# A change to a kernel

A Trainium2 kernel in Tile. Each change is traced through the code before it is run; then its result is given, and at the end why.

## The inputs

From the reference program:

~~~python
D_MODEL = 1024
BATCH = 1
SEQ = 256
DEPTH = 1
DEC_BATCH = 1
DEC_SEQ = 2048
PAST_LEN = 128
GRID_W = 64
WIN_ROWS = 8
WIN_COLS = 16
NA_HEADS = 8
NA_HEAD_DIM = D_MODEL // 16
NA_WIDTH = NA_HEADS * NA_HEAD_DIM
F_GROUPS = 8
F_GROUP_DIM = D_MODEL // 16
F_WIDTH = F_GROUPS * F_GROUP_DIM
MIX_WIDTH = NA_WIDTH + F_WIDTH
IN_WIDTH = 4 * NA_WIDTH + 2 * F_WIDTH
Q_BLOCK_COLS = 16
N_COL_BLOCKS = GRID_W // Q_BLOCK_COLS
K_SLAB_COLS = 2 * Q_BLOCK_COLS
RMS_EPS = 1e-6
NEG_INF = -1e30
kernel_name = 'hybrid_na_fourier_encoder'
_drawn_inputs = setup_inputs
def setup_inputs(seed: int = 0) -> dict:
    key = jax.random.key(seed)
    ks = jax.random.split(key, 12)
    f32 = jnp.float32
    nrm = lambda k, shp: jax.random.normal(k, shp, f32)
    return {
        'x_prompt': nrm(ks[0], (BATCH, SEQ, D_MODEL)),
        'x_sample': nrm(ks[1], (DEC_BATCH, DEC_SEQ, D_MODEL)),
        'w_in': nrm(ks[2], (DEPTH, D_MODEL, IN_WIDTH)) * D_MODEL ** -0.5,
        'rpb': nrm(ks[3], (DEPTH, NA_HEADS, 2 * WIN_ROWS - 1, 2 * WIN_COLS - 1)) * 0.5,
        'w_fourier': nrm(ks[4], (DEPTH, F_WIDTH, F_WIDTH)) * F_WIDTH ** -0.5,
        'b_fourier': nrm(ks[5], (DEPTH, F_WIDTH)) * 0.01,
        'g_pre': 1.0 + 0.1 * nrm(ks[6], (DEPTH, D_MODEL)),
        'g_na': 1.0 + 0.1 * nrm(ks[7], (DEPTH, NA_WIDTH)),
        'g_f': 1.0 + 0.1 * nrm(ks[8], (DEPTH, F_WIDTH)),
        'w_out': nrm(ks[9], (DEPTH, MIX_WIDTH, D_MODEL)) * MIX_WIDTH ** -0.5,
        'g_post': 1.0 + 0.1 * nrm(ks[10], (DEPTH, D_MODEL)),
    }
def setup_inputs(seed=0):
    import zlib
    import numpy as np
    out = dict(_drawn_inputs(seed))
    spreads = {}
    factors = {'b_fourier': 7.811}
    for name, (base, spread) in spreads.items():
        noise = np.random.default_rng([zlib.crc32(name.encode()), seed]).standard_normal(out[name].shape)
        drawn = base * np.exp(spread * noise) if base else spread * noise
        out[name] = __import__('jax').numpy.asarray(drawn.astype(out[name].dtype))
    for name, factor in factors.items():
        out[name] = (out[name] * factor).astype(out[name].dtype)
    return out
~~~

## The kernel

This version passes the check below. Parts that the changes do not touch are left out, as marked.

~~~python
from collections import deque
from contextlib import ExitStack
import numpy as np
import concourse.bacc as bacc
import concourse.bass as bass
import concourse.tile as tile
from concourse import mybir
from concourse.bass_utils import run_bass_kernel_spmd
F32 = mybir.dt.float32
F32R = mybir.dt.float32r
AF = mybir.ActivationFunctionType
ALU = mybir.AluOpType
PSUM = bass.MemoryType.PSUM
DRAM = bass.MemoryType.DRAM
TP, TS = 256, 2048
T = TP + TS
D = 1024
KC = 8
NA = 512
EPS = 1e-6
BIG = 1e30
NCOL = 1168
# ... lines 23 to 32 stand in the diff
WB = 2
SQ = 288
VB = 3
MAN = {mybir.EngineType.Activation, mybir.EngineType.DVE, mybir.EngineType.Pool, mybir.EngineType.SP}
def constants():
    c = {}
    c["ident"] = np.eye(128, dtype=np.float32)
    n1 = np.arange(128)
    f1 = np.zeros((128, 128))
# ... lines 42 to 48 left out
    for g in range(16):
        for kl in range(4):
            k1 = 4 * g + kl
            for k2 in range(16):
# ... lines 53 to 61 left out
                cb = 64 + ca
                r0 = (kl * 2) * 16 + n2
                r1 = (kl * 2 + 1) * 16 + n2
# ... lines 65 to 84 left out
    cs = np.zeros((128, 2, 64))
    c32 = np.zeros((128, 4, 96))
    for b in range(2):
        rows, cols = slice(64 * b, 64 * b + 64), slice(32 * b, 32 * b + 32)
        ang = 2 * np.pi * ((f[:, None] * sl[None, :]) % 64) / 64
        cs[rows, 0, cols] = np.cos(ang)
        cs[rows, 1, cols] = np.where(sl == 0, 0.0, np.sin(ang))
        for x in range(4):
            for r in range(3):
# ... lines 94 to 115 stand in the diff
def layout(inp):
    a = {}
    x = np.concatenate([inp["x_prompt"].reshape(TP, D), inp["x_sample"].reshape(TS, D)], 0)
    a["xn"] = x
    a["xt"] = x[:TP].reshape(4, 2, 32, KC, 128).transpose(1, 4, 3, 0, 2).reshape(2, 128, KC, 128)
    a["xs"] = x[TP:TP + 1024].reshape(4, 4, 2, 32, KC, 128).transpose(0, 2, 5, 4, 1, 3).reshape(8, 128, KC, 128)
    a["xm"] = np.concatenate([x[:TP].reshape(4, 2, 32, D).transpose(1, 0, 2, 3).reshape(2, 128, D),
                              x[TP:].reshape(2, 16, 2, 32, D).transpose(0, 2, 1, 3, 4).reshape(16, 128, D)])
    a["xq"] = x[TP:].reshape(2, 4, 4, 2, 32, 2, 4, 128).transpose(0, 5, 3, 7, 6, 1, 2, 4).reshape(2, 2, 2, 128, 4, 512)
    w = inp["w_in"][0].reshape(KC, 128, 6, 512)
    q, k, v, za, u, zf = [w[:, :, i] for i in range(6)]
    a["wv"] = v.reshape(2, 4, 128, 512).transpose(0, 2, 1, 3)
# ... lines 128 to 142 stand in the diff
    a["gmix"] = np.concatenate([inp["g_na"][0], inp["g_f"][0]]).reshape(8, 128).T
    a["wo"] = inp["w_out"][0].reshape(2, 4, 128, D)
    a["gpost"] = inp["g_post"][0].reshape(1, D)
    return {k: np.ascontiguousarray(v) for k, v in a.items()}
def pbc(ap, n=128):
    return bass.AP(tensor=ap.tensor, offset=ap.offset, ap=[[0, n]] + [list(d) for d in ap.ap[1:]])
def mm3(nc, out, lh, ll, rh, rl, first, last):
    nc.tensor.matmul(out, lh, rh, start=first, stop=False)
    nc.tensor.matmul(out, lh, rl, start=False, stop=False)
    nc.tensor.matmul(out, ll, rh, start=False, stop=last)
def build(tc, A, O):
    nc = tc.nc
    es = ExitStack()
    es.enter_context(tc.manual_schedule(engines={mybir.EngineType.PE}))
    cst = es.enter_context(tc.tile_pool(name="cst", bufs=1))
    dr = es.enter_context(tc.tile_pool(name="dr", bufs=1, space=DRAM))
# ... lines 159 to 165 stand in the diff
    vN, uN = [dr.tile([2, 32, 32, 512], F32, name=n) for n in ("vN", "uN")]
    sD = dr.tile([5, 128, 4, 512], F32, name="sD")
    xD = dr.tile([7, 128, 4, 512], F32, name="xD")
# ... lines 169 to 175 stand in the diff
    epst = cst.tile([128, 1], F32, name="epst")
    nc.vector.memset(epst, EPS)
    gpre = cst.tile([128, KC], F32, name="gpre")
    gmix = cst.tile([128, KC], F32, name="gmix")
    bfs = cst.tile([128, 4], F32, name="bfs")
    invt = cst.tile([128, 18], F32, name="invt")
# ... lines 182 to 188 stand in the diff
    hp = ph.enter_context(tc.tile_pool(name="hp", bufs=1))
    st = ph.enter_context(tc.tile_pool(name="st", bufs=2))
    ps = es.enter_context(tc.tile_pool(name="ps", bufs=3, space=PSUM))
    mmc = [0]
    def mmt(n):
        x = mmc[0] % 5 > 2
        mmc[0] += 1
        return ps.tile([128, n], F32, tag="t" if x else "a", name="mm", bufs=2 if x else 3)
    onesq = hp.tile([128, 128], F32, name="onesq")
    csm = hp.tile([128, 80], F32, name="csm")
    rmask = hp.tile([128, 48], F32, name="rmask")
# ... lines 200 to 202 left out
        return gp.tile(shape, dtype, tag="g", name=name)
# ... lines 204 to 211 left out
    wn = [0]
    def k8(dtype, name, shape=(128, 4, 512)):
        return hp.tile(list(shape), dtype, tag="k8", name=name, bufs=NK)
# ... lines 215 to 219 left out
    def split_w(m, src, ks=range(2)):
# ... lines 221 to 276 left out
    def spread_group(sg):
        ivp[sg] = [ps.tile([128, 512], F32, tag="b", name="iv", bufs=2) for b in range(2)]
        for b in range(2):
            spread(ivp[sg][b], 2 + 8 * sg + 4 * b, 4)
    def p_mm(m, c, kps):
# ... lines 282 to 284 left out
        for kk in range(2 * kps[0], 2 * kps[-1] + 2):
            mm3(nc, acc[m, c], xh_[:, kk], xl_[:, kk], W[m][kk][0], W[m][kk][1], kk == 0, kk == KC - 1)
    def vu_out(m, c):
# ... lines 288 to 290 left out
        nc.scalar.activation(o, acc.pop((m, c)), AF.Copy, scale=invt[:, x:x + 1])
        if s is not None:
            put_rows(m, 0, b, s, o)
# ... lines 294 to 303 stand in the diff
    VC = ((0, 0, 0, 24, 0), (1, 0, 8, 24, 0), (1, 1, 0, 8, 24), (2, 0, 24, 8, 0), (2, 1, 0, 24, 8), (3, 1, 8, 24, 0))
    def v_copy(i):
        x, b, c0, n, d0 = VC[i]
        nc.sync.dma_start(vD[x][:, d0:d0 + n], vN[b][:, c0:c0 + n])
# ... lines 308 to 332 left out
        for kh in range(2):
# ... lines 334 to 336 left out
    def n_scale(x, kh, b, ks=range(4)):
        v_ = nq[kh, b] if x is None else nq[x, kh, b]
        for k in ks if x is None else range(2):
            kk = 4 * kh + 2 * (x or 0) + k
# ... lines 341 to 361 left out
    def n_first(j):
        src = nq[((0, 0), (1, 0), (0, 0), (0, 1), "t3", (1, 0), (1, 1))[j]]
# ... lines 364 to 393 left out
    def op_split(j):
# ... lines 395 to 397 left out
        for x in range(2):
            src = r[x] if j < 2 else f_(r[x])
# ... lines 400 to 408 left out
    def vu(sg, S, hooks):
        seq = [(j, s) for j in range(3) for s in S]
# ... lines 411 to 450 left out
    def w_sums(i, last=False):
# ... lines 452 to 460 left out
    def a_split(i, j):
        x = ASRC[j]
        o = gt([128, 2, 4, 128], F32R, "wa")
        src = wr[i][x[0]][:, 4 * x[1]:4 * x[1] + 4] if type(x) is tuple else wo[i][:, x]
# ... lines 465 to 475 left out
    def b_raw(b):
        wh, wl = [gt(BS, F32R, "w" + x) for x in "hl"]
        src = wp_[b]
        if b < 12:
            nc.scalar.copy(wh, src)
            nc.vector.tensor_tensor(out=wl, in0=src, in1=wh.bitcast(F32), op=ALU.subtract)
        else:
            nc.scalar.activation(wh, src, AF.Copy, scale=-0.125)
            nc.vector.scalar_tensor_tensor(out=wl, in0=src, scalar=-0.125, in1=wh.bitcast(F32), op0=ALU.mult,
                                           op1=ALU.subtract)
# ... lines 486 to 511 stand in the diff
    nc.scalar.preload_act_table_set("natural_log_exp_and_others")
    nc.scalar.copy(warm, ones)
    f1 = st.tile([128, 128], F32, name="f1", bufs=1)
# ... lines 515 to 518 left out
    RV.extend(k8(F32, "rv") for x in range(2))
    RU.extend(k8(F32, "ru") for x in range(2))
# ... lines 521 to 532 left out
    for kp in range(4):
# ... lines 534 to 557 left out
    for kp in range(4):
# ... lines 559 to 576 left out
    for kp in range(4):
# ... lines 578 to 599 left out
    for c in range(3, 6):
# ... lines 601 to 608 left out
        if c == 4:
# ... lines 610 to 614 left out
            for k in range(KC):
                for t in range(2):
                    ts = slice(128 * t, 128 * t + 128)
# ... lines 618 to 633 left out
    for b in range(16):
        kind, blk = divmod(b, 4)
# ... lines 636 to 645 left out
        if b < 8:
            x, y = divmod(b, 2)
            n_scale(None, *divmod(x, 2)[::-1], range(2 * y, 2 * y + 2))
        elif b < 12:
# ... lines 650 to 653 left out
            op_split(b - 14)
        p = mmt(512)[:, :TP]
        wh, wl = wb.pop(b)
# ... lines 657 to 668 stand in the diff
            nc.sync.dma_start((kD if kind == 2 else qD)[blk, :, :TP], o)
    def call(f, *a):
        return lambda: f(*a)
# ... lines 672 to 681 stand in the diff
    for x in range(4, 7):
        at(3 * x - 12, n_first, x)
    for x in range(4):
# ... lines 685 to 703 left out
    for i in range(16):
        sg, pr = divmod(i, 8)
# ... lines 706 to 718 left out
        kind, blk = divmod(2 * pair(i), 4)
# ... lines 720 to 722 left out
            uu[name] = st.tile([128, 512], F32, tag="e", name=name, bufs=6)
            return uu[name]
        def dst(f, b):
# ... lines 726 to 738 stand in the diff
        def store(f):
            ts = slice(TP + 1024 * sg, TP + 1024 * sg + 1024)
            if kind < 2:
                silu_[0] = nc.scalar.activation(o[f], o[f], AF.Silu)
                nc.sync.dma_start(zD[kind, (blk + f) * 128:(blk + f) * 128 + 128, ts], o[f])
            else:
                nc.sync.dma_start((kD if kind == 2 else qD)[blk + f, :, ts], o[f])
        silu_ = [None]
        for j in range(7):
# ... lines 748 to 812 left out
            add = lambda o, u: nc.vector.tensor_tensor(out=e_(o), in0=uu[u], in1=p, op=ALU.add)
# ... lines 814 to 836 left out
    kp = es.enter_context(tc.tile_pool(name="kp", bufs=2, side="right"))
    tp = es.enter_context(tc.tile_pool(name="tp", bufs=1, side="right"))
    tp.tile([128, 8], F32, name="pad")
    jl = es.enter_context(tc.tile_pool(name="jl", bufs=3, side="right"))
# ... lines 841 to 843 left out
    ab = pf.enter_context(tc.tile_pool(name="ab", bufs=1))
    ptb = [ps.tile([128, 512], F32, tag="t", name="ptb", bufs=2) for i in range(2)]
# ... lines 846 to 848 left out
    sm = pg.enter_context(tc.tile_pool(name="smF", bufs=1))
# ... lines 850 to 860 left out
    AB = []
    for m in range(2):
        AB.append([ab.tile([128, 2, NCOL], F32R, name=f"ab{x}{m}") for x in "hl"])
    a32 = ab.tile([96, NCOL], F32R, name="a32")
    AC = [[x[:, c % 2] for x in AB[c // 2]] for c in range(4)]
    def split_ps(dh, dl, src, vec=False):
# ... lines 867 to 871 left out
        for out, cols in sts:
# ... lines 873 to 909 left out
    def pq32():
# ... lines 911 to 913 left out
        nc.scalar.copy(w32, p)
        nc.vector.tensor_tensor(out=w32[32:64], in0=p[32:64], in1=w32[32:64].bitcast(F32), op=ALU.subtract)
    for gq in range(4):
        for c in range(5):
            stage2(gq, zgs[gq], c)
        if gq == 2:
            pq(0)
# ... lines 921 to 1047 stand in the diff
        prep(g)
        prep_v(g)
    load_t(0, 1)
    wo1 = [[gt([128, 2, 512], F32R, "wo1") for c in range(4)] for n in range(2)]
    for n in range(2):
        for c in range(4):
            nc.sync.dma_start(wo1[n][c].bitcast(F32),
# ... lines 1055 to 1071 stand in the diff
        n = 386 if ti == 2 else 384
        cs = slice(384 * ti, 384 * ti + n)
        p1 = ps.tile([128, 512], F32, tag="a", name="py1")
        p2 = ps.tile([128, 512], F32, tag="b", name="py2", bufs=2)
        es_ = slice(e * 128, e * 128 + 128)
        for m, p in ((0, p1), (1, p2)):
            for c in range(2):
                mm3(nc, p[:, :n], PQ[m][0][:, c, es_], PQ[m][1][:, c, es_],
                    AB[m][0][:, c, cs], AB[m][1][:, c, cs], c == 0, m == 1 and c == 1)
# ... lines 1081 to 1083 left out
    def y_out(e, ti, p1, p2, n, f=None):
# ... lines 1085 to 1088 left out
        def comb(out, sl, op, view=None):
# ... lines 1090 to 1093 left out
        nk = 4 if ti == 2 else 6
# ... lines 1095 to 1128 left out
    for e in range(4):
        Y = sqy.tile([128, T], F32, tag="Y", name="Y", bufs=2)
        if e < 3:
# ... lines 1132 to 1141 left out
            for i in range(T // SQ if e < 2 else 1):
                ts = slice(i * SQ, i * SQ + SQ)
                if e == 0:
                    nc.scalar.activation(sqs[:, ts], Y[:, ts], AF.Square)
                elif e == 2:
                    sq = sm.tile([128, SQ], F32, tag="sqf", name="sqf", bufs=2)
                    nc.scalar.activation(sq[:, :TP], Y[:, :TP], AF.Square)
                    nc.gpsimd.tensor_tensor(out=sqs[:, :TP], in0=sqs[:, :TP], in1=sq[:, :TP], op=ALU.add)
                else:
                    sq = sm.tile([128, SQ], F32, tag="sqf", name="sqf", bufs=2)
# ... lines 1152 to 1155 left out
        py = y_mm(e, 2)
        scores(G[0])
        first_soft(G[0], lambda: y_out(e, 2, *py))
        py = y_mm(e, 0)
# ... lines 1160 to 1162 left out
        sq = sm.tile([128, SQ], F32, tag="sqf", name="sqf", bufs=2)
        y_out(e, 0, *py, lambda: (nc.scalar.copy(y0h[0], y0[:, 0]),
                                  nc.scalar.activation(sq[:, :TP], Y[:, :TP], AF.Square)))
        nc.vector.tensor_tensor(out=y0h[1], in0=y0[:, 0], in1=y0h[0].bitcast(F32), op=ALU.subtract)
        soft(G[0], 0)
        soft(G[0], 1)
        nc.sync.dma_start(y0[:, 0], yD[1, :, :, 128:256].rearrange("c p t -> p c t"))
        nc.sync.dma_start(y0[:, 1], zD[0, :, 128:256].rearrange("(c p) t -> p c t", p=128))
        scores(G[1])
# ... lines 1172 to 1178 stand in the diff
    pf.close()
    pt = ExitStack()
    jp = pt.enter_context(tc.tile_pool(name="jp", bufs=2))
    sm = pt.enter_context(tc.tile_pool(name="smA", bufs=2))
    ysq = sm.tile([128, T], F32, name="ysq", bufs=1)
    gpb = sm.tile([128, D], F32, name="gpb", bufs=1)
    V = nc.vector
    def rsq_ops(dst, ssum, n, scale):
# ... lines 1187 to 1189 left out
        V.tensor_scalar(s, ssum, -0.5 * scale, -0.5 * EPS, ALU.mult, ALU.add)
        def second():
            V.tensor_tensor(out=t, in0=y, in1=y, op=ALU.mult)
            V.tensor_tensor(out=t, in0=t, in1=s, op=ALU.mult)
            V.scalar_tensor_tensor(out=dst, in0=t, scalar=1.5, in1=y, op0=ALU.add, op1=ALU.mult)
        later.append(second)
    later = []
    def run_later():
# ... lines 1198 to 1204 stand in the diff
        d["raw"] = sm.tile([128, 4, 128], F32, tag="yr", name="yr", bufs=3)
        nc.sync.dma_start(d["raw"], yD[half, :, :, ts].rearrange("c p t -> p c t"))
        if half:
            d["z"] = sm.tile([128, 4, 128], F32, tag="yz", name="yz", bufs=1)
            nc.sync.dma_start(d["z"], zD[0, :, ts].rearrange("(c p) t -> p c t", p=128))
    def ys_mul(d):
        if d["half"]:
            nc.gpsimd.tensor_tensor(out=d["raw"], in0=d["raw"], in1=d["z"], op=ALU.mult)
# ... lines 1213 to 1222 left out
        V.tensor_tensor(out=d["l"], in0=d["raw"], in1=d["h"].bitcast(F32), op=ALU.subtract)
# ... lines 1224 to 1245 left out
    def f_evac(k):
# ... lines 1247 to 1255 left out
        else:
            V.tensor_scalar(o[:, ns], p, invf[:, t:t + 1], None, ALU.mult)
    def f_norm(ts):
        p = ps.tile([128, 18], F32, tag="c", name="pfn", bufs=1)
        for t in ts:
            nc.tensor.matmul(p[:, t:t + 1], sqs[:, t * 128:t * 128 + 128], ones, start=True, stop=True)
        ts = slice(ts[0], ts[-1] + 1)
        rsq_ops(invf[:, ts], p[:, ts], ts.stop - ts.start, 1.0 / 512)
# ... lines 1264 to 1278 stand in the diff
            else:
                V.tensor_copy(o[:z, h, :n], ptb[h][:z, :n])
        g["pt"] = g.get("pt", []) + [o]
    yt = {}
# ... lines 1283 to 1316 stand in the diff
           5: [(Y, 512, 1110)], 6: [(Y, 1110, 1708)], 7: [(Y, 1708, 2304)]}
    ftiles[0]["h"], ftiles[0]["l"] = y0h
    y_parts(ftiles[1])
    ftiles[1]["raw"], ftiles[1]["z"] = y0[:, 0], y0[:, 1]
    nc.sync.dma_start(yD[1, 3, :, TP:], Y[:, TP:])
    f_mm(0)
    transp(G[0], 0)
# ... lines 1324 to 1332 left out
    pv(G[0])
    ys_load(ftiles[2])
    prep_v(G[2])
    prep(G[4])
    for k in range(2, len(G) + 1):
        pr, i = divmod(k, 9)
# ... lines 1339 to 1353 stand in the diff
            wp = pt.enter_context(tc.tile_pool(name="wp", bufs=1, side="right"))
            WO.extend(wp.tile([128, 4, D], F32R, name="w0%d" % x) for x in range(2))
        if 24 <= k < 32:
# ... lines 1357 to 1371 left out
        if g:
# ... lines 1373 to 1380 left out
            if k in (32, 34):
                a_norm(atiles[:6] if k == 32 else atiles[6:10])
        else:
            a_mm(atiles[0], 0, range(6))
            a_norm(atiles[10:14])
        if f:
# ... lines 1387 to 1394 stand in the diff
        run_later()
        for v, x0, x1 in YSQ.get(k, []):
            nc.scalar.activation(v[:, x0:x1], v[:, x0:x1], AF.Square)
            V.tensor_tensor(out=sqs[:, x0:x1], in0=sqs[:, x0:x1], in1=v[:, x0:x1], op=ALU.add)
        if g:
            f_mm(k, range(6, 12))
        else:
            a_mm(atiles[0], 0, range(6, 12))
        if pr < 3 and i == 8:
# ... lines 1404 to 1411 stand in the diff
            f_evac(k)
        if f:
            pv(f)
        if k == 12:
            pq_.close()
        if k + 1 < len(G):
            prep_v(G[k + 1])
# ... lines 1419 to 1425 stand in the diff
            nc.sync.dma_start(d["xt"], A["xn"][d["t"] * 128:d["t"] * 128 + 128, :])
        if k == 32:
            ys_load(atiles[0])
        if k in (34, 35):
            ys_load(atiles[k - 33])
            of_load(atiles[k - 34])
        if k == 36:
            ys_split(atiles[1])
    def evac(d, p, ns, q):
        of, sa = d["of"], d["sa"]
        V.scalar_tensor_tensor(out=of[:, ns], in0=p, scalar=inva[:, d["i"]:d["i"] + 1], in1=of[:, ns],
                               op0=ALU.mult, op1=ALU.add)
# ... lines 1438 to 1485 left out
        V.tensor_tensor(out=og[:, 512:], in0=ptb[1], in1=d["of"][:, 512:], op=ALU.mult)
# ... lines 1487 to 1524 left out
def kernel(**inputs):
    arrays = {**layout({k: np.asarray(v) for k, v in inputs.items()}), **constants()}
    nc = bacc.Bacc("TRN2", target_bir_lowering=False, num_devices=1, dynamic_dma_scratch_size=1024)
    A = {k: nc.dram_tensor(k, v.shape, mybir.dt.from_np(v.dtype), kind="ExternalInput").ap()
# ... lines 1529 to 1535 left out
~~~

## The check

Each version is built for the chip and then run in the instruction-level simulator with its race detector on. The run must end, and the outputs must be finite and agree with the reference within bounds. A version can fail by a data race, a semaphore race, a deadlock, NaN or inf, wrong values, a read of memory that it has not written, or a refusal by the build. The simulator fills memory that was never written with NaN and refuses most reads of bytes that still belong to an earlier tile. Tile gives a tile its slot at its first write; tiles of one tag take their slots in the order in which the code first writes them, while other ready work may be reordered; a deadlock over slots is found when the kernel is built.

## Change 1, to the kernel above

~~~diff
--- before.py
+++ after.py
@@ -23,10 +23,11 @@
 NG = 13
 NK = 16
 BP = (3, 5)
-NR = (11, 15, 15, 12)
-K0 = (0, 4, 12, 20)
+HALF = ((0, 28), (4, 8), (12, 16), (20, 24))
 KW = (24, 32, 32, 24)
 KC0 = (0, 8, 24, 40)
+KP0 = (0, 8, 24, 32)
+ORD = ((0, 1, 2, 3, 4, 5, 6, 7, 8, 9, 10), (7, 8, 9, 10, 0, 1, 2, 3, 4, 5, 6))
 YB = 2
 NS = 2
 PB = 2
@@ -94,22 +95,23 @@
                 c32[rows, x, 32 * r + 4 * (2 * x + b)] = (-1.0) ** f
     c["cs"] = cs
     c["c32"] = c32
-    cm = np.zeros((128, 2, 40))
+    cm = np.zeros((128, 2, 32))
     cs_ = np.zeros((128, 80))
     rm = np.zeros((128, 48))
     for p in range(128):
+        half, i, qc = p // 64, p // 16 % 4, p % 16
         for b in range(2):
-            ws = min(max(32 * b + p % 32 - 8, 0), 48)
-            kc = 24 * b + np.arange(40)
+            cb = 2 * b + half
+            ws = min(max(16 * cb + qc - 8, 0), 48)
+            kc = KP0[cb] + np.arange(32)
             cm[p, b] = np.where((kc >= ws) & (kc < ws + 16), 0.0, BIG)
-        i, qc = divmod(p, 16)
         for cb, j in ((0, slice(0, 24)), (1, slice(24, 56)), (3, slice(56, 80))):
             ws = min(max(16 * cb + qc - 8, 0), 48)
             kc = KC0[cb] + np.arange(KW[cb])
             cs_[p, j] = np.where((kc >= ws) & (kc < ws + 16), 0.0, BIG)
-        for r0, j in ((max(i - 4, 0), np.arange(11)), (i, 11 + np.arange(15)), (min(i, 4), 26 + np.arange(12))):
-            rm[p, j] = np.where((j - j[0] >= r0) & (j - j[0] < r0 + 8), 0.0, BIG)
-    c["cmask"] = cm.reshape(128, 80)
+        j = np.array(ORD[half])
+        rm[p, :11] = np.where((j >= i) & (j < i + 8), 0.0, BIG)
+    c["cmask"] = cm.reshape(128, 64)
     c["csmask"] = cs_
     c["rmask"] = rm
     return {k: np.ascontiguousarray(v.astype(np.float32)) for k, v in c.items()}
@@ -128,15 +130,22 @@
     a["wu"] = u.reshape(4, 2, 128, 512).transpose(0, 2, 1, 3)
     a["wz"] = np.stack([m[:, :, h * 128:(h + 1) * 128].transpose(1, 0, 2) for m in (zf, za, k, q) for h in range(4)])
     rpb = inp["rpb"][0]
-    d = np.arange(40)[None, :] - np.arange(32)[:, None]
-    cols = np.clip(np.stack([d, d - 8]) + 15, 0, 30)
-    rows = np.arange(4)[None, :] - np.arange(4)[:, None] + 7
-    a["tp"] = rpb[:, rows[:, None, None, :, None], cols[None, :, :, None, :]].reshape(4, 2, 4, 2, 32, 4, 40) \
-        .transpose(0, 2, 4, 3, 1, 5, 6).reshape(4, 128, 640)
-    d = np.arange(32)[None, :] - np.arange(16)[:, None]
+    i, c = np.arange(4), np.arange(16)
+    rows = np.arange(4)[None, :] - i[:, None] + 7
+    tp = np.zeros((4, 2, 2, 4, 16, 2, 2, 4, 32), np.float32)
+    for b in range(2):
+        for half in range(2):
+            cb = 2 * b + half
+            cols = np.clip(KP0[cb] + np.arange(32)[None, :] - 16 * cb - c[:, None] + 15, 0, 30)
+            tp[:, 0, half, :, :, b] = rpb[:, rows[:, None, :, None], cols[None, :, None, :]] \
+                .reshape(4, 2, 4, 16, 4, 32).transpose(0, 2, 3, 1, 4, 5)
+    a["tp"] = tp[:, 0].reshape(4, 128, 512)
+    d = np.arange(32)[None, :] - c[:, None]
     cols = np.clip(np.concatenate([d[:, :24], d - 8, d[:, :24] - 8], 1) + 15, 0, 30)
-    rows = np.clip(np.arange(15)[None, :] - np.arange(8)[:, None] + 3, 0, 14)
-    a["tr"] = rpb[:, rows[:, None, :, None], cols[None, :, None, :]].reshape(8, 128, 1200)
+    rows = np.stack([np.concatenate([np.arange(8)[None, :] - i[:, None] + (7, 3)[half],
+                                     np.array(ORD[half])[None, :] - i[:, None] + 3], 1) for half in range(2)])
+    rows = np.clip(rows, 0, 14)
+    a["tr"] = rpb[:, rows[:, :, None, :, None], cols[None, None, :, None, :]].reshape(8, 128, 1520)
     a["wf"] = inp["w_fourier"][0].reshape(4, 128, 512).transpose(1, 0, 2)
     a["bf"] = inp["b_fourier"][0].reshape(4, 128).T
     a["gpre"] = inp["g_pre"][0].reshape(KC, 128).T
@@ -159,7 +168,7 @@
     qD = dr.tile([4, 128, T], F32, name="qD")
     kD = dr.tile([4, 128, T], F32, name="kD")
     vD = [dr.tile([32, w, 512], F32, name="vD%d" % i) for i, w in enumerate(KW)]
-    vP = dr.tile([2, 4, 40, 512], F32, name="vP")
+    vP = dr.tile([4, 4, 32, 512], F32, name="vP")
     zD = dr.tile([2, 512, T], F32, name="zD")
     ZD = dr.tile([128, 16, 512], F32, name="ZD")
     uD = dr.tile([TP, 512], F32, name="uD")
@@ -169,7 +178,7 @@
     oD = dr.tile([T, D], F32, name="oD")
     yD = dr.tile([2, 4, 128, T], F32, name="yD")
     woD = dr.tile([2, 2, 4, 128, D], F32, name="woD")
-    tD = [dr.tile([4, 128, 2, 80 * n], F32, name="tD%d" % n) for n in (11, 15, 12)]
+    tD = dr.tile([4, 128, 2, 1520], F32, name="tD")
     ident = cst.tile([128, 128], F32, name="ident")
     ones = cst.tile([128, 1], F32, name="ones")
     nc.vector.memset(ones, 1.0)
@@ -182,7 +191,7 @@
     invf = cst.tile([128, 18], F32, name="invf")
     inva = cst.tile([128, 18], F32, name="inva")
     dnyq = cst.tile([128, 2], F32, name="dnyq")
-    cm = cst.tile([128, 2, 40], F32, name="cm")
+    cm = cst.tile([128, 80], F32, name="cm")[:, :64].rearrange("p (b x) -> p b x", b=2)
     pf = ExitStack()
     gp = es.enter_context(tc.tile_pool(name="gp", bufs=NG))
     ph = ExitStack()
@@ -294,10 +303,11 @@
         elif m == "u":
             nc.sync.dma_start(uD[c * 128:c * 128 + 128, :], o)
         else:
+            nc.sync.dma_start(vP[3 * c].rearrange("r c e -> (r c) e"), o)
             for r in range(4):
-                nc.sync.dma_start(vP[c, r, 8 * c:8 * c + 32], o[32 * r:32 * r + 32])
-                x = 24 * (1 - c)
-                nc.sync.dma_start(vP[1 - c, r, 32 * c:32 * c + 8], o[32 * r + x:32 * r + x + 8])
+                for x in range(2):
+                    n, k0 = (24, 8 - 8 * c) if x == c else (8, 24 * (1 - c))
+                    nc.sync.dma_start(vP[1 + x, r, 24 * c if x == 0 else 8 * c:][:n], o[32 * r + k0:32 * r + k0 + n])
     def put_rows(m, sg, b, s, o):
         r = 16 * sg + 4 * s
         nc.sync.dma_start((vN if m == "v" else uN)[b, r:r + 4].rearrange("r c e -> (r c) e"), o)
@@ -486,26 +496,18 @@
         wb[b] = wh, wl
     mt = []
     def t_load(x):
-        mt.extend(k8(F32, "mt", (128, 2048)) for y in range(2))
-        nc.sync.dma_start(mt[0][:, :1200], A["tr"][x])
+        mt.append(k8(F32, "mt", (128, 2048)))
+        nc.sync.dma_start(mt[0][:, :1520], A["tr"][x])
     def t_mask(x, q):
-        rows = lambda a: a.rearrange("p (i x) -> p i x", x=80)
-        base, out = rows(mt[0][:, :1200]), rows(mt[1][:, :1840])
+        t = mt[0][:, :1520].rearrange("p (i x) -> p i x", x=80)
         if q == 0:
-            nc.vector.tensor_tensor(out=base, in0=csm.unsqueeze(1).to_broadcast([128, 15, 80]), in1=base,
-                                    op=ALU.subtract)
-            return
-        o, i, m0, n = ((out[:, :11], base[:, 4:], 0, 11), (out[:, 11:], base[:, :12], 26, 12), (base, base, 11, 15))[q - 1]
-        nc.gpsimd.tensor_tensor(out=o, in0=i, in1=rmask[:, m0:m0 + n].unsqueeze(2).to_broadcast([128, n, 80]),
-                                op=ALU.add)
-    def t_store(x, q):
+            nc.vector.tensor_tensor(out=t, in0=csm.unsqueeze(1).to_broadcast([128, 19, 80]), in1=t, op=ALU.subtract)
+        else:
+            nc.gpsimd.tensor_tensor(out=t[:, 8:], in0=t[:, 8:],
+                                    in1=rmask[:, :11].unsqueeze(2).to_broadcast([128, 11, 80]), op=ALU.add)
+    def t_store(x):
         pr, h = divmod(x, 2)
-        if q == 0:
-            nc.sync.dma_start(tD[0][pr][:, h], mt[1][:, :880])
-            nc.sync.dma_start(tD[2][pr][:, h], mt[1][:, 880:1840])
-        else:
-            nc.sync.dma_start(tD[1][pr][:, h], mt[0][:, :1200])
-            mt.clear()
+        nc.sync.dma_start(tD[pr][:, h], mt.pop()[:, :1520])
     man = ExitStack()
     man.enter_context(tc.manual_schedule(engines=MAN))
     warm = cst.tile([128, 1], F32, name="warm")
@@ -657,12 +659,15 @@
         for k in range(KC):
             mm3(nc, p, wh[:, k], wl[:, k], hp_[:, k], lp_[:, k], k == 0, k == KC - 1)
         o = st.tile([128, 256], F32, tag="f", name="f", bufs=3)
-        if kind % 2:
-            i, d = p, o
-        else:
-            i = p.rearrange("p (b r c) -> p b r c", b=2, c=32)
-            d = o.rearrange("p (r b c) -> p b r c", b=2, c=32)
-        nc.scalar.activation(d, i, AF.Silu if kind < 2 else AF.Copy)
+        if kind == 1:
+            v = [(o, p)]
+        elif kind == 3:
+            v = [(o[:, 128 * x:128 * x + 128].rearrange("p (x r c) -> p r x c", x=2, c=16),
+                  p[:, 128 * x:128 * x + 128].rearrange("p (r x c) -> p r x c", x=2, c=16)) for x in range(2)]
+        else:
+            v = [(o.rearrange("p (r b c) -> p b r c", b=2, c=32), p.rearrange("p (b r c) -> p b r c", b=2, c=32))]
+        for d, i in v:
+            nc.scalar.activation(d, i, AF.Silu if kind < 2 else AF.Copy)
         if kind < 2:
             nc.sync.dma_start(zD[kind, blk * 128:blk * 128 + 128, :TP], o)
         else:
@@ -672,10 +677,10 @@
     def t_step(x, j):
         if j == 0:
             t_load(x)
-        for q in {3: (0, 1), 4: (2,), 5: (3,)}.get(j, ()):
-            t_mask(x, q)
-        if j > 4:
-            t_store(x, j - 5)
+        if j in (3, 4):
+            t_mask(x, j - 3)
+        if j == 5:
+            t_store(x)
     hooks = {}
     def at(i, f, *a):
         hooks.setdefault(i, []).append(call(f, *a))
@@ -726,13 +731,13 @@
             if kind % 2 == 0:
                 return o[f].rearrange("p (x b c) -> p b x c", b=2, c=32)[:, b]
             if kind == 1:
-                return o[f].rearrange("p (a b j) -> p b a j", b=2, j=256)[:, b]
+                return o[f][:, 512 * b:512 * b + 512]
             return o[f].rearrange("p (y b x c) -> p y x b c", y=2, b=2, c=16)[:, b]
         def src(a):
             if kind % 2 == 0:
                 return a.rearrange("p (x c) -> p x c", c=32)
             if kind == 1:
-                return a.rearrange("p (a j) -> p a j", j=256)
+                return a
             return a.rearrange("p (x b c) -> p x b c", b=2, c=16)
         def comb(f, b, u, p, op=ALU.add):
             nc.vector.tensor_tensor(out=dst(f, b), in0=src(uu[u]), in1=src(p), op=op)
@@ -921,127 +926,127 @@
     pq(1)
     pq32()
     pg.close()
-    KQ = T // 4
     def load_k(pr):
-        kh = kp.tile([128, T], F32R, tag="kh", name="kh")
-        kl = kp.tile([128, T], F32R, tag="kl", name="kl")
-        return kh, kl
-    def fetch_k(kk, pr, x):
-        ts = slice(x * (T // 2), (x + 1) * (T // 2))
-        nc.sync.dma_start(kk[1][:, ts].bitcast(F32), kD[pr, :, ts])
-    def split_k(kk, x):
-        ts = slice(x * KQ, (x + 1) * KQ)
-        nc.scalar.copy(kk[0][:, ts], kk[1][:, ts].bitcast(F32))
-        nc.gpsimd.tensor_tensor(out=kk[1][:, ts], in0=kk[1][:, ts].bitcast(F32), in1=kk[0][:, ts].bitcast(F32),
-                                op=ALU.subtract)
+        k = KK[pr] = kp.tile([128, T], F32, tag="kh", name="kk")
+        for x in range(2):
+            ts = slice(x * (T // 2), (x + 1) * (T // 2))
+            nc.sync.dma_start(k[:, ts], kD[pr, :, ts])
+    KK = {}
     TB = {}
     def load_t(pr, kind):
         t = TB[pr, kind] = tp.tile([128, 2400], F32, tag="tb", name="tb", bufs=2)
         if kind == 0:
-            nc.sync.dma_start(t[:, :640], A["tp"][pr])
-            nc.sync.dma_start(t[:, 640:].rearrange("p (h x) -> p h x", h=2), tD[0][pr])
-        else:
-            n = 80 * (15, 12)[kind - 1]
-            nc.sync.dma_start(t[:, :2 * n].rearrange("p (h x) -> p h x", h=2), tD[kind][pr])
+            nc.sync.dma_start(t[:, :512], A["tp"][pr])
+            nc.sync.dma_start(t[:, 512:1792].rearrange("p (h x) -> p h x", h=2), tD[pr][:, :, :640])
+        else:
+            nc.sync.dma_start(t[:, :1760].rearrange("p (h x) -> p h x", h=2), tD[pr][:, :, 640:])
     def mask_p(pr):
-        v = TB[pr, 0][:, :640].rearrange("p (b x c) -> p b x c", b=2, c=40)
-        nc.gpsimd.tensor_tensor(out=v, in0=cm.unsqueeze(2).to_broadcast([128, 2, 8, 40]), in1=v, op=ALU.subtract)
+        v = TB[pr, 0][:, :512].rearrange("p (b x c) -> p b x c", b=2, c=32)
+        nc.gpsimd.tensor_tensor(out=v, in0=cm.unsqueeze(2).to_broadcast([128, 2, 8, 32]), in1=v, op=ALU.subtract)
     def group(pr, i):
         if i == 0:
-            return dict(pr=pr, R=None, ts=slice(0, TP), k0=0, nr=4, t=[(24 * b, 40) for b in range(2)])
+            return dict(pr=pr, R=None, ts=slice(0, TP), nr=4, kw=(32, 32))
         R, hc = divmod(i - 1, 2)
-        t0 = TP + 512 * R + 256 * hc
-        return dict(pr=pr, R=R, hc=hc, ts=slice(t0, t0 + 256), k0=4 + K0[R], nr=NR[R],
-                    t=[(KC0[2 * hc + b], KW[2 * hc + b]) for b in range(2)])
+        return dict(pr=pr, R=R, hc=hc, ts=slice(TP + 512 * R, TP + 512 * R + 512), nr=11 if R else 8,
+                    kw=KW[2 * hc:2 * hc + 2])
+    def halves(g):
+        a, b = HALF[g["R"]]
+        return [(0, 256, a)] if b == a + 4 and b % 16 else [(0, 128, a), (128, 128, b)]
     def prep(g):
-        pr, ts = g["pr"], g["ts"]
-        g["qh"] = jl.tile([128, 256], F32R, tag="qh", name="qh", bufs=4)
-        g["ql"] = jl.tile([128, 256], F32R, tag="ql", name="ql", bufs=4)
+        pr = g["pr"]
+        ql = g["q"] = jl.tile([128, 256], F32, tag="q", name="q", bufs=4)
         if g["R"] is None:
-            q = qD[pr, :, ts].rearrange("p (b x) -> p b x", b=2)
-        else:
-            sg, x = divmod(g["R"], 2)
-            t0 = TP + 1024 * sg + 512 * g["hc"]
-            q = qD[pr, :, t0:t0 + 512].rearrange("p (b x) -> p b x", b=2)[:, :, 128 * x:128 * x + 128]
-        nc.sync.dma_start(g["ql"].bitcast(F32).rearrange("p (b x) -> p b x", b=2), q)
+            nc.sync.dma_start(ql, qD[pr, :, :TP])
+            return
+        for x, n, r in halves(g):
+            t0 = TP + 1024 * (r // 16) + 512 * g["hc"]
+            q = qD[pr, :, t0:t0 + 512].rearrange("p (b x) -> p b x", b=2)[:, :, 16 * (r % 16):16 * (r % 16) + n // 2]
+            nc.sync.dma_start(ql.rearrange("p (b x) -> p b x", b=2)[:, :, x // 2:x // 2 + n // 2], q)
     def prep_v(g):
         cs = slice(g["pr"] * 128, g["pr"] * 128 + 128)
-        g["v"] = jl.tile([128, 7, 128], F32, tag="v", name="v", bufs=VB)
-        g["ch"], j = [], 0
-        for b, (c0, w) in enumerate(g["t"]):
-            n = g["nr"] * w
-            if g["R"] is None:
-                src = vP[b]
+        v = g["v"] = jl.tile([128, 8, 128], F32, tag="v", name="v", bufs=VB)
+        g["za"] = jl.tile([128, 256], F32, tag="za", name="za", bufs=VB)
+        g["ch"], g["pp"] = [], []
+        if g["R"] is None:
+            nc.sync.dma_start(v[:, :4], vP.rearrange("k r c e -> (r c) k e")[:, :, cs])
+            nc.sync.dma_start(g["za"], zD[1, cs, :TP])
+            for b in range(2):
+                g["ch"].append([(0, 128)])
+                g["pp"].append([(0, x, 128, 2 * b + x, True, True) for x in range(2)])
+            return
+        r0, r1 = HALF[g["R"]]
+        for b, w in enumerate(g["kw"]):
+            n = 4 * w
+            src = vD[2 * g["hc"] + b]
+            parts = ((0, 3, r0 - 4), (3, 1, r1 + 3)) if g["R"] else ((0, 2, 0), (2, 2, 24))
+            for j, m, r in parts:
+                nc.sync.dma_start(v[:n, 4 * b + j:4 * b + j + m],
+                                  src[r:r + 4 * m].rearrange("r c e -> (r c) e")[:, cs]
+                                  .rearrange("(j p) e -> p j e", p=n))
+            if g["R"]:
+                g["ch"].append([(0, n), (n, n), (2 * n, 3 * w)])
+                g["pp"].append([(1, None, n, 4 * b + 1, True, False), (2, None, 3 * w, 4 * b + 2, False, False),
+                                (0, 0, n, 4 * b, False, False), (0, 1, n, 4 * b + 3, False, True)])
             else:
-                src = vD[2 * g["hc"] + b][K0[g["R"]]:K0[g["R"]] + g["nr"]]
-            src = src.rearrange("r c e -> (r c) e")
-            m = -(-n // 128)
-            z = -(-n // m)
-            f = n // z
-            nc.sync.dma_start(g["v"][:z, j:j + f], src[:z * f, cs].rearrange("(j p) e -> p j e", p=z))
-            if n % z:
-                nc.sync.dma_start(g["v"][:n % z, j + f], src[z * f:, cs])
-            ch = [(z * x, min(z, n - z * x), j + x) for x in range(m)]
-            g["ch"].append(ch)
-            j += len(ch)
-        g["za"] = jl.tile([128, 256], F32, tag="za", name="za", bufs=VB)
-        nc.sync.dma_start(g["za"], zD[1, cs, g["ts"]])
-    def split_q(g):
-        qh, ql = g["qh"], g["ql"]
-        nc.scalar.copy(qh, ql.bitcast(F32))
-        nc.gpsimd.tensor_tensor(out=ql, in0=ql.bitcast(F32), in1=qh.bitcast(F32), op=ALU.subtract)
+                g["ch"].append([(0, n), (n, n)])
+                g["pp"].append([(j, x, n, 4 * b + 2 * x + j, j == 0, j == 1) for x in range(2) for j in range(2)])
+        for x, n, r in halves(g):
+            t0 = TP + 1024 * (r // 16) + 512 * g["hc"] + 32 * (r % 16)
+            nc.sync.dma_start(g["za"][:, x:x + n], zD[1, cs, t0:t0 + n])
     def scores(g):
         nr = g["nr"]
-        kk = [k.rearrange("p (r c) -> p r c", c=64) for k in KK[g["pr"]]]
+        kk = KK[g["pr"]].rearrange("p (r c) -> p r c", c=64)
         if "w" in g:
-            sp = [ps.tile([128, 480], F32, tag="c", name="s", bufs=1), *ptb,
-                  ps.tile([128, 480], F32, tag="a", name="s", bufs=3)]
-        else:
-            sp = [ps.tile([128, 480], F32, tag="b" if x == 3 else "a", name="s", bufs=2 if x == 3 else 3)
+            sp = [ps.tile([128, 352], F32, tag="c", name="s", bufs=1), *ptb,
+                  ps.tile([128, 352], F32, tag="a", name="s", bufs=3)]
+        else:
+            sp = [ps.tile([128, 352], F32, tag="b" if x == 3 else "a", name="s", bufs=2 if x == 3 else 3)
                   for x in range(4)]
-        for b, (c0, w) in enumerate(g["t"]):
-            for x in range(3):
-                q = g["ql" if x == 2 else "qh"]
+        R = g["R"]
+        for b, w in enumerate(g["kw"]):
+            if R is None:
+                seq = [(y, 0, 4, 0, KP0[2 * b + y]) for y in range(2)]
+            else:
+                c0, r = KC0[2 * g["hc"] + b], 4 + HALF[R][0] - 4 * (R > 0)
+                seq = [(0, r, 11, 0, c0), (1, r + 11, 4, 0, c0), (1, r + 4, 7, 4, c0)] if R else \
+                    [(y, r + 24 * y, 8, 0, c0) for y in range(2)]
+            for y, k, n, j, c0 in seq:
                 for h in range(2):
                     hs = slice(64 * h, 64 * h + 64)
-                    nc.tensor.matmul(sp[2 * b + h][:, :nr * w], q[hs, 128 * b:128 * b + 128],
-                                     kk[x == 1][hs, g["k0"]:g["k0"] + nr, c0:c0 + w], start=x == 0, stop=x == 2)
+                    nc.tensor.matmul(sp[2 * b + h][64 * y:64 * y + 64, j * w:(j + n) * w],
+                                     g["q"][hs, 128 * b + 64 * y:128 * b + 64 * y + 64],
+                                     kk[hs, k:k + n, c0:c0 + w], start=True, stop=True)
         g["s"] = sp
         if "w" in g:
             return
-        wide = [w == 32 or w == 40 and b for b, (c0, w) in enumerate(g["t"])]
-        g["w"] = [jp.tile([128, 2, 480 if x else 360], F32, tag="ww" if x else "wn", name="w", bufs=WB) for x in wide]
+        wide = [w == 32 and (g["R"] is not None or b) for b, w in enumerate(g["kw"])]
+        g["w"] = [jp.tile([128, 2, 352 if x else 264], F32, tag="ww" if x else "wn", name="w", bufs=WB) for x in wide]
         g["m"] = [jp.tile([128, 8], F32, tag="m", name="m", bufs=4) for b in range(2)]
     def rows(a, w):
         return a.rearrange("p (i x) -> p i x", x=w)
     def bias_max(g, b, h):
-        nr, w = g["nr"], g["t"][b][1]
+        nr, w = g["nr"], g["kw"][b]
         n = nr * w
         if g["R"] is None:
             tv = rows(TB[g["pr"], 0][:, (2 * b + h) * n:(2 * b + h) * n + n], w)
         else:
-            kind = (0, 1, 1, 2)[g["R"]]
-            x0 = (kind == 0) * 640 + h * nr * 80
+            x0 = (g["R"] == 0) * 512 + h * nr * 80
             c0 = (0, 24, 24, 56)[2 * g["hc"] + b]
-            tv = rows(TB[g["pr"], kind][:, x0:x0 + nr * 80], 80)[:, :, c0:c0 + w]
+            tv = rows(TB[g["pr"], int(g["R"] > 0)][:, x0:x0 + nr * 80], 80)[:, :, c0:c0 + w]
         nc.vector.tensor_tensor_reduce(out=rows(g["w"][b][:, h, :n], w), in0=rows(g["s"][2 * b + h][:, :n], w), in1=tv,
                                scale=1.0, scalar=3.0e38, op0=ALU.add, op1=ALU.min, accum_out=g["m"][b][:, h:h + 1])
     def exps(g, b, h):
-        w, m = g["w"][b][:, h, :g["nr"] * g["t"][b][1]], g["m"][b]
+        w, m = g["w"][b][:, h, :g["nr"] * g["kw"][b]], g["m"][b]
         nc.scalar.activation(w, w, AF.Exp, bias=m[:, h:h + 1], scale=-1.0, accum_out=m[:, 2 + h:3 + h])
     def soft(g, b):
         m = g["m"][b]
         nc.vector.reciprocal(m[:, 4:6], m[:, 2:4])
         for h in range(2):
-            w = g["w"][b][:, h, :g["nr"] * g["t"][b][1]]
+            w = g["w"][b][:, h, :g["nr"] * g["kw"][b]]
             nc.gpsimd.tensor_scalar(w, w, m[:, 4 + h:5 + h], 1.0, ALU.mult, ALU.mult)
     G = [group(pr, i) for pr in range(4) for i in range(9)]
-    sc = load_k(0)
-    KK = {0: load_k(0)}
-    for x in range(2):
-        fetch_k(KK[0], 0, x)
-    for x in range(4):
-        split_k(KK[0], x)
+    sc = kp.tile([128, T], F32, tag="kl", name="sc", bufs=1)
+    load_k(0)
     load_t(0, 0)
     mask_p(0)
     for g in G[:2]:
@@ -1055,17 +1060,15 @@
                               woD[1, :, c, :, n * 512:n * 512 + 512].rearrange("x p d -> p x d"))
     prep(G[2])
     prep(G[3])
-    for g in G[:2]:
-        split_q(g)
     pg = ExitStack()
     sm = pg.enter_context(tc.tile_pool(name="smY", bufs=2))
     sqy = pq_.enter_context(tc.tile_pool(name="sqy", bufs=1, side="right"))
     y0 = sqy.tile([128, 2, 4, 128], F32, name="y0")
-    for t, (g, x) in enumerate(zip(G, (0, 640))):
+    for t, (g, x) in enumerate(zip(G, (0, 512))):
         g["w"] = []
-        for c0, w in g["t"]:
+        for w in g["kw"]:
             n = 2 * g["nr"] * w
-            g["w"].append(sc[0][:, x:x + n].bitcast(F32).rearrange("p (h x) -> p h x", h=2))
+            g["w"].append(sc[:, x:x + n].rearrange("p (h x) -> p h x", h=2))
             x += n
         g["m"] = [sqy.tile([128, 8], F32, name="m%d%d" % (t, b)) for b in range(2)]
     def y_mm(e, ti):
@@ -1172,7 +1175,6 @@
         py = y_mm(e, 1)
         first_soft(G[1])
         nc.vector.tensor_tensor(out=sqs[:, :TP], in0=sqs[:, :TP], in1=sq[:, :TP], op=ALU.add)
-        split_q(G[2])
         soft(G[1], 0)
         y_out(e, 1, *py)
     pg.close()
@@ -1198,7 +1200,7 @@
         while later:
             later.pop(0)()
     ftiles = [{"t": t, "half": 1} for t in range(18)]
-    atiles = [{"t": t, "half": 0, "i": t} for t in range(18)]
+    atiles = [{"t": t, "half": 0, "i": i} for i, t in enumerate((0, 1, 2, 3, 16, 17, *range(4, 16)))]
     def ys_load(d):
         t, half = d["t"], d["half"]
         ts = slice(t * 128, t * 128 + 128)
@@ -1264,15 +1266,15 @@
     def a_norm(ds):
         p = ps.tile([128, 128], F32, tag="c", name="pna", bufs=1)
         for j, d in enumerate(ds):
-            nc.tensor.matmul(p[:, j:j + 1], ysq[:, d["t"] * 128:d["t"] * 128 + 128], ones, start=True, stop=True)
+            nc.tensor.matmul(p[:, j:j + 1], ysq[:, d["i"] * 128:d["i"] * 128 + 128], ones, start=True, stop=True)
         n = len(ds)
         rsq_ops(inva[:, ds[0]["i"]:ds[0]["i"] + n], p[:, :n], n, 1.0 / 512)
     def transp(g, b):
         ch = g["ch"][b]
         n, z = len(ch) * 128, ch[0][1]
-        o = jp.tile([128, 2, 512], F32, tag="pt", name="pt", bufs=PB)
+        o = jp.tile([128, 2, 384], F32, tag="pt", name="pt", bufs=PB)
         for h in range(2):
-            for j, (c0, nk, v) in enumerate(ch):
+            for j, (c0, nk) in enumerate(ch):
                 nc.tensor.transpose(ptb[h][:nk, j * 128:j * 128 + 128], g["w"][b][:, h, c0:c0 + nk], ident)
             if h == 0:
                 nc.scalar.copy(o[:z, h, :n], ptb[h][:z, :n])
@@ -1283,34 +1285,46 @@
     def pv(g):
         pr, R = g["pr"], g["R"]
         p = ps.tile([128, 2, 128], F32, tag="c", name="pv", bufs=1)
-        for b, ch in enumerate(g["ch"]):
-            for j, (c0, nk, v) in enumerate(ch):
+        for b, pp in enumerate(g["pp"]):
+            for j, y, nk, v, first, last in pp:
+                o = slice(0, 128) if y is None else slice(64 * y, 64 * y + 64)
                 for h in range(2):
                     hs = slice(64 * h, 64 * h + 64)
-                    nc.tensor.matmul(p[hs, b], g["v"][:nk, v, hs], g["pt"][b][:nk, h, j * 128:j * 128 + 128],
-                                     start=j == 0, stop=j == len(ch) - 1)
+                    nc.tensor.matmul(p[hs, b, o], g["v"][:nk, v, hs], g["pt"][b][:nk, h, j * 128 + o.start:j * 128 + o.stop],
+                                     start=first, stop=last)
+        ts = g["ts"]
         if R is None:
-            ts, hc, c = slice(0, TP), 0, 32
-            za = g["za"].rearrange("p (b r c) -> p b r c", b=2, c=32)
-            view = lambda a: a.rearrange("p (r b c) -> p b r c", b=2, c=32)
-        else:
-            ts, hc, c = slice(TP + 512 * R, TP + 512 * R + 512), g["hc"], 16
+            hc = 0
+            za = g["za"].rearrange("p (b r x c) -> p b x r c", b=2, x=2, c=16)
+            view = lambda a: a.rearrange("p (r b x c) -> p b x r c", b=2, x=2, c=16)
+            cut = lambda a: a.rearrange("p b (x r c) -> p b x r c", x=2, c=16)
+            cuts = lambda a: [a[:, b] for b in range(2)]
+        else:
+            cuts = lambda a: [a]
+            hc = g["hc"]
             za = g["za"].rearrange("p (r b c) -> p b r c", b=2, c=16)
             view = lambda a: a.rearrange("p (r x b c) -> p x b r c", x=2, b=2, c=16)[:, hc]
-        p4 = p.rearrange("p b (r c) -> p b r c", c=c)
+            cut = lambda a: a.rearrange("p b (r c) -> p b r c", c=16)
+        p4 = cut(p)
+        both = lambda f, *a: [f(*x) for x in zip(*(cuts(y) for y in a))]
         if hc == 0:
             yt[0] = jp.tile([128, 512], F32, tag="y", name="y", bufs=YB)
         y = yt[0][:, :ts.stop - ts.start]
-        V.tensor_tensor(out=view(y), in0=p4, in1=za, op=ALU.mult)
+        both(lambda o, i, z: V.tensor_tensor(out=o, in0=i, in1=z, op=ALU.mult), view(y), p4, za)
         if pr == 0:
-            nc.scalar.activation(view(ysq[:, ts]), p4, AF.Square)
+            both(lambda o, i: nc.scalar.activation(o, i, AF.Square), view(ysq[:, ts]), p4)
         else:
             sq = jp.tile([128, 256], F32, tag="sqa", name="sqa", bufs=2)
-            s4 = sq.rearrange("p (b r c) -> p b r c", b=2, c=c)
-            nc.scalar.activation(s4, p4, AF.Square)
-            nc.gpsimd.tensor_tensor(out=view(ysq[:, ts]), in0=view(ysq[:, ts]), in1=s4, op=ALU.add)
+            s4 = cut(sq.rearrange("p (b x) -> p b x", b=2))
+            nc.scalar.activation(sq, p.rearrange("p b x -> p (b x)"), AF.Square)
+            both(lambda o, i: nc.gpsimd.tensor_tensor(out=o, in0=o, in1=i, op=ALU.add), view(ysq[:, ts]), s4)
         if R is None or hc:
-            nc.sync.dma_start(yD[0, pr, :, ts], y)
+            if R == 0:
+                for x, r in enumerate(HALF[0]):
+                    nc.sync.dma_start(yD[0, pr, :, TP + 64 * r:TP + 64 * r + 256], y[:, 256 * x:256 * x + 256])
+            else:
+                t0 = 0 if R is None else TP + 64 * HALF[R][0]
+                nc.sync.dma_start(yD[0, pr, :, t0:t0 + y.shape[1]], y)
     WO = []
     NT = {4: range(2, 4), 8: range(4, 8), 10: range(8, 13), 12: range(13, 18)}
     YSQ = {2: [(Y2, 256, 512), (Y2, 512, 1024)], 3: [(Y, 256, 512), (Y2, 1024, 1664)], 4: [(Y2, 1664, 2304)],
@@ -1339,15 +1353,11 @@
         g, f = G[k] if k < len(G) else None, G[k - 1] if k else None
         if pr < 3:
             if i == 3:
-                KK[pr + 1] = load_k(pr + 1)
-                for x in range(2):
-                    fetch_k(KK[pr + 1], pr + 1, x)
-            if i == 7:
+                load_k(pr + 1)
+            if i == 5:
                 load_t(pr + 1, 0)
         if 0 < pr < 4 and i == 0:
             load_t(pr, 1)
-        if pr < 4 and i == 3:
-            load_t(pr, 2)
         if k == 9:
             nc.sync.dma_start(gpb, pbc(A["gpost"]))
         if k == 23:
@@ -1387,8 +1397,6 @@
             transp(f, 1)
         if g:
             soft(g, 1)
-            if k + 1 < len(G):
-                split_q(G[k + 1])
             if k == 2:
                 ys_mul(ftiles[x])
                 ys_load(ftiles[x + 1])
@@ -1404,8 +1412,6 @@
             mask_p(pr + 1)
         if k % 2 and x < 18:
             ys_split(ftiles[x])
-        if pr < 3 and i in (5, 6, 7, 8):
-            split_k(KK[pr + 1], i - 5)
         if k == 34:
             ys_split(atiles[0])
         if g:
@@ -1419,7 +1425,7 @@
         if k + 3 < len(G):
             prep(G[k + 3])
         if k == 28:
-            xk = [kp.tile([128, T], F32, tag=x, name="xk") for x in ("kh", "kl")]
+            xk = [kp.tile([128, T], F32, tag=x, name="xk", bufs=n) for x, n in (("kh", 2), ("kl", 1))]
         if 32 <= k < 36:
             x, d = k - 32, atiles[k - 32]
             d["xt"] = xk[x // 2][:, x % 2 * D:x % 2 * D + D]
~~~

### Trace

1. Hunks in order.
 - Constants: `HALF`, `KP0`, `ORD` replace `NR`, `K0`. Masks `cm` (128×64), `rm` (11 columns used).
 - Layout: `tp` 4×128×512, `tr` 8×128×1520.
 - DRAM: `vP` [4,4,32,512], one `tD`. The `cm` tile becomes an 80-wide tile sliced to 64.
 - `vP` writes; `t_load/t_mask/t_store` with one `mt` tile (tag k8).
 - Prompt q evacuation; za order in `dst/src`.
 - Attention: `load_k` in fp32 (tag kh), `load_t`, `group`, `prep`, `prep_v`, `scores`, `bias_max`; `split_q/split_k` removed; `sc` one tile of tag kl.
 - `atiles` order, `a_norm`, `transp`, `pv`, loop hooks, `xk`.

2. Row schedule. R=0 holds query rows 0-3 and 28-31, R=1 4-11, R=2 12-19, R=3 20-27: all 32. `halves` splits R=0 and R=2 (16%16=0), and gives one piece of 256 for R=1 and R=3. For R=2, pieces (0,128,12) and (128,128,16) read q offsets 16·12=192..255 of segment 0 and 0..63 of segment 1; each column block has 256 elements, in bounds. Destination `[:, :, x//2:x//2+n//2]` is 0..63 and 64..127.

3. Score keys. For R=1, `r = 4+4-4 = 4`: half 0 takes K rows 4..14, that is keys 0..10, right for queries 4..7. Half 1 takes K rows 15..18 (keys 11..14) into columns 0..4w, then rows 8..14 (keys 4..10) into 4w..11w. `ORD[1]` = 7..10, 0..6 names that order for bias and mask. For R=3, r=20 and the last K row is 34, below 36. For R=0, K rows 4..11 and 28..35 fit.

4. Do two `start=True` matmuls in one bank harm each other? The two y=1 matmuls write disjoint columns. The Trainium skill's PSUM page says the flag clears bits and not data, and neither result is accumulated onto later. The two h values use different row tiles, but `sp[2*b+h]` gives each its own bank; different y are column tiles. Both operands are F32, K=64, M=64, at most 352 columns.

5. V chunks for R>0. `(0, 3, r0-4)` loads keys a-4..a-1, a..a+3, a+4..a+7; `(3, 1, r1+3)` loads a+7..a+10. Chunk 1 (both halves: a..a+3) meets v1; chunk 2 with 3w rows (a+4..a+6) meets v2; chunk 0 meets v0 for half 0 and v3 for half 1. R=3 ends at key 30. R=0 uses rows 0..7 and 24..31. Index 4b+3 reaches 7 of 8.

6. `pv` accumulation. The starting matmul `(1, None, ..., True, False)` covers all 128 columns of b; chunk 2 adds to all, chunk 0 adds to each half. The next b's start clears bits in the bank, but b=0 is complete by then. The same holds for x=1 in R=0. The two h values write different quadrants. The `(0,0)` piece never carries stop; the PSUM page says `last_mm` acts like 0x0, so the sum is unaffected.

7. Does `transp` copy unwritten PSUM? For R>0 it copies `ptb[h][:z, :n]` with z=4w, n=384, while chunk 2 writes only 3w rows: rows 72..95 or 96..127, columns 256..383, are leftovers. They are not used, since `pv` reads `[:nk]` with nk=3w. They must still have been written. The scores now reach at most column 255 of `ptb`. The previous version had 352 = 118+118+116, so it copied rows 116-117 through column 383, while its scores reached 263 in `ptb[0]` and earlier transposes 88 rows. The passing version therefore needed an earlier, wider write of the same tiles, whose lines are left out. Rows 72..127 are probably in that write; this is a residual risk.

8. Prompt. `vP[3*c]` gets columns 0..31 and 32..63. Slab 1 (columns 8..39): c=0 writes 24 at 0 from offset 8, c=1 writes 8 at 24 from 0. Slab 2 (24..55): c=0 writes 8 at 0 from 24, c=1 writes 24 at 8 from 0. Every row is covered. q is evacuated as (half, row, column), matching `128*b+64*y`. K columns reach 32+32=64.

9. Bias tables. `tp` assignment axes (pr,i,c,h,r,k) match its transpose; flattened, b·h·128 matches `(2*b+h)*n`. `tr` rows: R=0 offsets +7 and +3 (24-28+7), R>0 +3 in both halves. Column `cs_` needs p%16 only. `t_mask` touches 19 rows, then rows 8..18 with 11 mask columns; `rm` tests j in [i,i+8). The store follows at j=5, and a j of 6 does nothing. `load_t` takes 2·640 at 512 and 2·880 at 0, matching `x0`.

10. Slots. tb: (pr,0) is last needed at i=2 and its successor loads at i=5; `load_t(pr,1)` at i=0 takes the table last used at i=8. K tiles alternate: KK[2] is finished at k=26, so `xk[0]` at k=28 finds it free, and `xk[1]` follows `sc`. `sc` holds 512+384+512=1408 of 2304. q keeps four slots with `prep(G[k+3])`. Space falls: one 9216-byte K buffer and the qh tiles disappear, against 1.5 KiB more for v.

11. za. Segment layout is now hc·512 + row·32; `512*hc + 32*(r % 16)` selects it, last piece 384..511. In `pv`, (r b c) agrees with p's (half·4+i, c). The prompt is split by `cuts` into three free dimensions.

12. Output order. ysq is in group order; `atiles` t = 0,1,2,3,16,17,4..15 agrees (rows 28-31 are tiles 16,17). `a_norm` uses `i`, and yD stores use `HALF`, so row loads by `t` are right. At k=32 the first six positions need only prompt and R=0.

13. Left out: the load of `cm`, and any other user of `sc[1]` or `g["t"]`; printed lines show none.

14. No printed line yields a fault. The riskiest access is the leftover PSUM rows in `transp`; `[:nk]` in `pv` keeps them out of the result, and the former 118-row copy shows the tiles were already written that wide. The forecast is a pass.

Verdict before the run: it passes the check (chance of passing: 78 in 100).

### Result

The version passed the check. It also gave the right result on a Trainium2 chip.

## Why change 1 passed

A near version read memory that it had not written, or went out of bounds:

~~~text
RuntimeError: Attempt to read data for sbuf tensor f_1211 (id: 161) accessed memory that's potentially conflicting with
  - f_1101 (line 661, 
~~~

From that version to this one:

~~~diff
--- before.py
+++ after.py
@@ -663,7 +663,6 @@
             v = [(o, p)]
         elif kind == 3:
-            v = [(a[:, 128 * x:128 * x + 128] for a in (o, p)) for x in range(2)]
-            v = [(d.rearrange("p (x r c) -> p r x c", x=2, c=16), i.rearrange("p (r x c) -> p r x c", x=2, c=16))
-                 for d, i in v]
+            v = [(o[:, 128 * x:128 * x + 128].rearrange("p (x r c) -> p r x c", x=2, c=16),
+                  p[:, 128 * x:128 * x + 128].rearrange("p (r x c) -> p r x c", x=2, c=16)) for x in range(2)]
         else:
             v = [(o.rearrange("p (r b c) -> p b r c", b=2, c=32), p.rearrange("p (b r c) -> p b r c", b=2, c=32))]
@@ -988,5 +987,5 @@
                 g["ch"].append([(0, n), (n, n), (2 * n, 3 * w)])
                 g["pp"].append([(1, None, n, 4 * b + 1, True, False), (2, None, 3 * w, 4 * b + 2, False, False),
-                                (0, 0, n, 4 * b, False, True), (0, 1, n, 4 * b + 3, False, True)])
+                                (0, 0, n, 4 * b, False, False), (0, 1, n, 4 * b + 3, False, True)])
             else:
                 g["ch"].append([(0, n), (n, n)])
~~~

The easiest place to break was the prompt q evacuation. For `kind == 3` the passing list builds both pairs with `128 * x` evaluated inside its own loop, so `o[:, 0:128]` and `o[:, 128:256]` are each written before the DMA to `qD` reads all of `o`.

The near version put generators in the list: `(a[:, 128 * x:128 * x + 128] for a in (o, p))`. They run only when the second comprehension unpacks them, after the first has ended with x = 1. Both pairs then name columns 128..255, and columns 0..127 of `o` stay unwritten. The tag `f` has three slots, so those bytes still belong to an earlier tile. That fits the message: tile f_1211 is read over bytes of f_1101, both named `f`. The reader is not printed; likely it is the DMA into `qD`.

The other line that differs, the stop flag of the `(0, 0, n, 4 * b, ...)` piece, belongs to the PSUM matmuls of `pv`, and this message about an SBUF tile named `f` does not report it. The deciding rules are Python's late binding in the code and the checker's refusal to read an earlier tile's bytes. By the code, the near version would send stale data into half of the prompt q on a chip (not run).

The remaining layouts agree: keys, masks, V chunks and `atiles` recount correctly.

The trace in hindsight. The forecast was right, but the decisive place got one clause: step 8, "q is evacuated as (half, row, column)". That is true, yet the two 128-column writes that cover all 256 columns were not counted.

False is step 14: "the former 118-row copy shows the tiles were already written that wide". A 118-row copy reaches row 117; the new copy with w = 32 takes 4·32 = 128 rows, to row 127, so it shows nothing about rows 118..127.

Step 7's "probably in that write" is a guess on left-out lines; the pass settles that the checker accepts that copy. Step 13's doubt about the `cm` load and other users of `sc[1]` and `g["t"]` is settled by the pass too.

To carry over. Where an evacuation is split into slices built by comprehensions, evaluate each index when it is actually used and count that the slices cover every byte the following DMA reads; a generator made in a list comprehension and consumed after it sees the loop's last value.
